# A change to a kernel

A Trainium2 kernel in raw Bass. Each change is traced through the code before it is run; then its result is given, and at the end why.

## The inputs

From the reference program:

~~~python
D_MODEL = 1024
BATCH = 1
SEQ = 256
DEPTH = 2
N_MIXERS = 2
ROPE_THETA = 500000.0
ROT_DIM = 16
Q_BLOCK = 128
NORM_EPS = 1e-6
NEG_INF = -1e30
DA_HEAD_DIM = 64
DA_V_DIM = 2 * DA_HEAD_DIM
DA_HEADS = D_MODEL // DA_V_DIM
NSA_HEAD_DIM = 64
NSA_HEADS = D_MODEL // NSA_HEAD_DIM
NSA_KV_GROUPS = 2
NSA_HEADS_PER_GROUP = NSA_HEADS // NSA_KV_GROUPS
NSA_CMP_BLOCK = 32
NSA_CMP_STRIDE = 16
NSA_CMP_HIDDEN = 4 * NSA_HEAD_DIM
NSA_SEL_BLOCK = 64
NSA_TOP_N = 16
NSA_WINDOW = 512
NSA_FORCE = 1e4
NSA_IN_DIM = NSA_HEADS * NSA_HEAD_DIM + 6 * NSA_KV_GROUPS * NSA_HEAD_DIM + 3 * NSA_HEADS
MOE_GROUPS = 4
MOE_EXPERTS_PER_GROUP = 8
MOE_EXPERTS = MOE_GROUPS * MOE_EXPERTS_PER_GROUP
MOE_TOP_K = 2
MOE_HIDDEN = D_MODEL // 4
GRID_W = 64
ROPE_THETA_2 = 10000.0
EPS = 1e-6
PLE_DIM = 256
MLA_HEADS = 8
MLA_Q_LORA = 256
MLA_KV_LORA = 128
MLA_NOPE = 64
MLA_ROPE = 32
MLA_V = 64
GLA_HEADS = 4
GLA_DK = 64
GLA_DV = 128
GLA_GATE_RANK = 16
GLA_GATE_NORM = 16.0
GLA_CHUNK = 64
def setup_inputs(seed=0):
    out = dict(first_inputs(seed))
    for name, value in second_inputs(seed + 1).items():
        if name != "x":
            out[name + "_2"] = value
    return out
def setup_inputs(seed=0):
    import zlib
    import numpy as np
    out = dict(_drawn_inputs(seed))
    spreads = {}
    factors = {'diff_lambda': 6.576,
     'diff_subln_g': 3.99,
     'nsa_cmp_pos': 8.0,
     'nsa_cmp_b1': 8.0,
     'moe_b_group': 8.0,
     'moe_b_expert': 6.658,
     'mla_q_norm_2': 8.0,
     'mla_kv_norm_2': 8.0,
     'gla_gate_w_fwd_2': 4.258,
     'gla_gate_b_fwd_2': 8.0,
     'gla_gate_w_bwd_2': 4.289,
     'gla_gate_b_bwd_2': 8.0,
     'gla_norm_2': 8.0,
     'gqa_q_norm_2': 8.0,
     'gqa_k_norm_2': 8.0,
     'ple_gate_b_2': 8.0}
    for name, (base, spread) in spreads.items():
        noise = np.random.default_rng([zlib.crc32(name.encode()), seed]).standard_normal(out[name].shape)
        drawn = base * np.exp(spread * noise) if base else spread * noise
        out[name] = __import__('jax').numpy.asarray(drawn.astype(out[name].dtype))
    for name, factor in factors.items():
        out[name] = (out[name] * factor).astype(out[name].dtype)
    return out
~~~

## The kernel

This version passes the check below. Parts that the changes do not touch are left out, as marked.

~~~python
import itertools
import math
from contextlib import ExitStack
import numpy as np
import concourse.bass as bass
from concourse import mybir
F32 = mybir.dt.float32
BF16 = mybir.dt.bfloat16
I32 = mybir.dt.int32
U32 = mybir.dt.uint32
ALU = mybir.AluOpType
ACT = mybir.ActivationFunctionType
AX = mybir.AxisListType.X
P = 128
T = 256
TT = T // P
D = 1024
C = D // P
# ... lines 19 to 21 left out
RING = 12
# ... lines 23 to 27 left out
NCMP = T // 16 - 1
E1, TOPK, E1_FF = 32, 2, 256
BLK = 32
E1_BLOCKS = (TOPK * T + E1 * (BLK - 1)) // BLK + 1
E1_GROUPS = E1_BLOCKS // 4
E1_FIXED = (0, 8, 16, 24)
E1_LATER = E1_GROUPS - 1
E1_PLACES = 4 * E1_LATER
# ... lines 36 to 50 stand in the diff
    return at
N_CONST = _layout()
N_FIRST = CONST["ones64"][0]
N_CST = CONST["eighth"][0]
# ... lines 55 to 61 left out
def shape_constants():
    c = np.zeros((P, N_CONST), np.float32)
    def put(name, a):
        at, n = CONST[name]
        c[:a.shape[0], at:at + n] = a
    def rotation(size, base, half, parts):
        r = np.zeros((P, P), np.float32)
        for b in range(base, parts, size):
            for i in range(half):
                r[b + half + i, b + i] = -1.0
                r[b + i, b + half + i] = 1.0
        return r
    i = np.arange(P)
    put("ident", np.eye(P, dtype=np.float32))
    put("ones", np.ones((P, P), np.float32))
    put("mean", np.full((P, P), 1.0 / D, np.float32))
    put("ones64", (i[:, None] // 64 == i[None, :] // 64).astype(np.float32))
    put("rot64", rotation(64, 0, 32, P))
    put("before", (i[:, None] < i[None, :]).astype(np.float32))
    same = i[:, None] // 64 == i[None, :] // 64
    put("tri_f", (same & (i[:, None] <= i[None, :])).astype(np.float32))
    put("tri_b", (same & (i[:, None] >= i[None, :])).astype(np.float32))
# ... lines 84 to 90 stand in the diff
    put("bump", np.broadcast_to(np.where(own < 0, BLK, 0).astype(np.float32), (P, E1)))
    put("first", np.broadcast_to(np.where(own < 0, -BLK, BLK * (E1_AWAY + own)).astype(np.float32), (P, E1)))
    put("spill", np.broadcast_to(np.where(own < 0, 0, -BLK - BLK * (E1_AWAY + own)).astype(np.float32), (P, E1)))
# ... lines 94 to 100 stand in the diff
        axis = rot_dim // 2
        inv = (np.float32(10000.0) ** (-np.arange(0, axis, 2, dtype=np.float32) / np.float32(axis))).astype(np.float32)
        ang = np.concatenate([row[:, None] * inv, col[:, None] * inv], axis=-1)
        return np.cos(ang).astype(np.float32).T, np.sin(ang).astype(np.float32).T
    cos, sin = axial(32)
    cm, sm = np.ones((96, T), np.float32), np.zeros((96, T), np.float32)
    cm[64:96], sm[64:96] = np.tile(cos, (2, 1)), np.concatenate([-sin, sin])
    put("cos_m", cm)
    put("sin_m", sm)
    cos, sin = axial(64)
    put("cos_g", np.tile(cos, (4, 1)))
    put("sin_g", np.tile(sin, (4, 1)))
    put("eighth", (np.arange(48)[None, :] - 16 == i[:, None] // 8).astype(np.float32))
    put("mod8", (np.arange(C)[None, :] == i[:, None] % 8).astype(np.float32))
    put("fold", (i[:, None] % 32 == np.arange(2 * NCMP)[None, :]).astype(np.float32))
    end = np.arange(NCMP) * 16 + 31
    put("cmp_ok", np.concatenate([(end[None, :] <= (i + P * tt)[:, None]) for tt in range(TT)], 1).astype(np.float32))
    put("cmp_bd", ((i[:, None] % 32 // 16 == np.arange(2)[None, :]) & (i[:, None] % 16 < NCMP)).astype(np.float32))
    inv = (np.float32(500000.0) ** (-np.arange(0, ROT_DIM, 2, dtype=np.float32) / np.float32(ROT_DIM))).astype(np.float32)
    turn = np.where(i % 64 < ROT_DIM // 2, -inv[i % 8], inv[i % 8])
    put("inv_freq", np.where(i % 64 < ROT_DIM, turn, 0.0).astype(np.float32)[:, None])
    return c
def program(nc, A, out):
    ctx = ExitStack()
    with ctx:
        sems = {}
        def S(name):
            if name not in sems:
                sems[name] = ctx.enter_context(nc.semaphore(name))
            return sems[name]
        def sb(name, shape, dt=F32):
            return ctx.enter_context(nc.sbuf_tensor(name, shape, dt))
        ps = ctx.enter_context(nc.psum_tensor("ps", [P, 8, 512], F32))
        ring = sb("ring", [P, RING, SLOT])
        cst = sb("cst", [P, N_CST])
        xT = sb("xT", [P, C, T])
# ... lines 137 to 145 stand in the diff
        cosd = sb("cosd", [P, 2, T])
        identb = sb("identb", [P, P], BF16)
        trib = sb("trib", [P, P], BF16)
        colsA = sb("colsA", [P, 3, P])
        rows1b = sb("rows1", [P, 1100])
        rows1 = rows1b[0:1, :]
        wrb = sb("wr", [P, 2 * C * 52])
        gwb = sb("gw", [P, 2, T])
        extra = sb("extra", [P, 1536])
        cpad = extra[:, 1280:1536].rearrange("p (k n) -> p k n", k=C)
        mod = sb("mod", [P, 2, 48])
        modA = sb("modA", [P, 5, C])
        st = sb("st", [P, T])
        pn = sb("pn", [P, 512])
        rtmp = sb("rtmp", [P, 512])
        mx = sb("mx", [P, 2, 16])
# ... lines 162 to 175 stand in the diff
        eighth, mod8 = chunk_places[:, 0:48], chunk_places[:, 48:56]
        turned1 = rows1b[:, 1024:1040].rearrange("p (a k) -> p a k", a=2)
        turned2 = rows1b[:, 1040:1072].rearrange("p (a l k) -> p a l k", a=2, l=2)
        eps_col = misc[:, 63:64]
        def K(name, parts=P):
            at, n = CONST[name]
            return cst[0:parts, at:at + n]
        ident = K("ident")
# ... lines 184 to 191 stand in the diff
        Yg = qT[:, 0:4, :].rearrange("p c t -> p (c t)")
        hid2, hidT2 = hid, pb[:, :, :].rearrange("p b n -> p (b n)").rearrange("p (c s) -> p c s", s=P)
        Yg2 = hid2
        def halves(x):
# ... lines 196 to 202 stand in the diff
                  [vt[:, 0:1024], vt[:, 1024:2048]],
                  [tiles(qT, 0, 4), tiles(qT, 4, 4)],
                  [tiles(hT, 0, 4), tiles(hT, 4, 4)],
                  [extra[:, 0:1536], cst[:, CONST["cos_g"][0]:CONST["cos_g"][0] + 512]],
                  [pb[:, :, :].rearrange("p b n -> p (b n)"), tiles(kT, 0, 4)],
                  [tiles(kT, 4, 4), sqb[:, :]]]
# ... lines 209 to 214 left out
        sq = kT[:, :, :].rearrange("p c t -> p (c t)")
        rowsA = qT[:, 0:2, :].rearrange("p c t -> p (c t)")[:, 0:3 * P].rearrange("p (a n) -> p a n", a=3)
        posi = yT[:, 2, :].bitcast(I32)
# ... lines 218 to 231 left out
        R1, at = {}, 0
# ... lines 233 to 314 left out
        for which, off in (("s", 256), ("w", 512)):
# ... lines 316 to 409 left out
        for tt in range(TT):
# ... lines 411 to 561 left out
        def pn_columns(i, c, tt):
            first = next(b for b in pn_batch if i in b)[0] if i < 8 else 8
            at = 0
# ... lines 565 to 578 left out
        def step(kind, pairs, rows, first=True, last=True, out=None, scale=64 ** -0.5, coef=None, cmp=None):
# ... lines 580 to 599 left out
        for k, xs in st_span.items():
# ... lines 601 to 605 left out
        for k, xs in st_span.items():
# ... lines 607 to 636 left out
        at = [flat(qT)[:, 1024 * d:1024 * d + 1024].rearrange("p (a n) -> p a n", a=8) for d in range(2)]
        stt_ = [flat(kT)[:, 1024 * d:1024 * d + 1024].rearrange("p (c n v) -> p c n v", c=2, n=4) for d in range(2)]
        gE = [[vt[:, 0:512], vt[:, 512:1024], vt[:, 1024:1536]], [rt[:, 0:512], rt[:, 512:1024], scr[:, 0:512]]]
        kd = [v.rearrange("p (c t) -> p c t", c=2) for v in (vt[:, 1536:2048], scr[:, 512:1024])]
# ... lines 641 to 648 left out
        def rtv(first, n, parts=P, **kw):
            v = rt[0:parts, first:first + n]
            return v.rearrange("p (a n) -> p a n", **kw) if kw else v
        rt_lg = rtv(0, 72, a=TT)
        rt_g8, rt_m8, rt_oh4 = rtv(72, 16, a=TT), rtv(88, 16, a=TT), rtv(104, 8, a=TT)
        rt_le, rt_L = rtv(112, 64, a=TT), rtv(304, 64, a=TT)
# ... lines 655 to 676 stand in the diff
            for tt in range(TT):
                sp.dma_start(sq[:, 1024 * tt:1024 * tt + 1024], A["x"][0, P * tt:P * tt + P, :]).then_inc(S("x_in"), 16)
            def load(n, dst, src, wait=True):
                if n >= RING:
                    sp.wait_ge(S("slot_used"), n - RING + 1)
                sp.dma_start(dst, src).then_inc(S(f"slot{n % RING}"), 16)
# ... lines 683 to 720 left out
            def load_experts1(m):
# ... lines 722 to 724 left out
                def fixed(s):
                    n, (w, j) = n0 + s, divmod(s, 4)
                    sp.wait_ge(S("slot_used"), n - RING + 1)
                    sp.dma_start(ring[:, n % RING, :], srcs[w][m, E1_FIXED[j]]).then_inc(S(f"slot{n % RING}"), 16)
# ... lines 729 to 732 left out
                def routed(g, s, e, on):
                    n, w = n0 + 12 * g + s, s // 4
                    sp.wait_ge(S("slot_used"), n - RING + 1)
                    sp.dma_start(ring[:, n % RING, :], srcs[w][m, e], cond=on > 0).then_inc(S(f"slot{n % RING}"), 16)
                for s in range(12):
                    fixed(s)
                sp.wait_ge(S("ids_ready"), m + 1)
                for g in range(1, E1_GROUPS):
                    at = [block_at(g, j) for j in range(4)]
                    for s in range(12):
                        routed(g, s, *at[s % 4])
            def load_experts2(l):
# ... lines 745 to 756 left out
                def load_guests(gs):
                    for g in gs:
                        at = 0
                        for piece in guests[g]:
                            n = piece.shape[-1]
                            sp.dma_start(piece, rows(0, GUESTS[g])[:, at:at + n]).then_inc(S(f"guest{guest_batch(g)}"), 16)
# ... lines 763 to 781 left out
                sp.dma_start(hT[:, 0:2, :], A["p_2"][l, 0].rearrange("(a p) n -> p a n", p=P)).then_inc(S("p_in"), 16)
# ... lines 783 to 790 left out
                for half in range(2):
                    for s in range(44, 48):
                        n, cols = e2_slot[l, E2_GROUPS - 1, s], slice(1024 * half, 1024 * half + 1024)
                        if half == 0:
                            sp.wait_ge(S("slot_used"), n - RING + 1)
                        sp.dma_start(ring[:, n % RING, cols], rows(E2_GROUPS - 1, s)[:, cols])\
                            .then_inc(S(f"slot{n % RING}" if half else "first_halves"), 16)
# ... lines 798 to 824 left out
        def _(pe):
            mmul = nc.tensor.matmul
            def slot_in(n):
                pe.wait_ge(S(f"slot{n % RING}"), 16 * (n // RING + 1))
# ... lines 829 to 865 left out
            def pn_sums(b):
                for i in pn_batch[b]:
# ... lines 868 to 870 left out
                    for c in range(n // T):
                        for tt in range(TT):
                            for a in range(len(srcs)):
                                at = n * a + T * c + P * tt
# ... lines 875 to 877 left out
            def pn_spread(i):
# ... lines 879 to 882 left out
                for c in range(n // T):
                    for tt in range(TT):
                        for h in range(w):
                            at, m = pn_columns(i, c, tt).start + h, P // w
# ... lines 887 to 909 left out
            def norm(n):
                first = square_sum if n < 5 else mean_sum
# ... lines 912 to 939 left out
            def router_rows(m, bank, c0):
# ... lines 941 to 943 left out
                if m < 2:
                    mmul(ps[:, bank, c0:c0 + 36], K("ones", 1), rows1[0:1, RB0 + 36 * m:RB0 + 36 * m + 36],
                         start=False, stop=True)
                    for k in range(C):
                        r, at = 32 * (k // 2), 16 - 16 * (k % 2)
# ... lines 949 to 985 left out
            def ada_columns(xs, banks):
                pe.wait_ge(S("ada_evac"), 1 + xs[-1] + 1)
# ... lines 988 to 1015 left out
            def attention(name):
                xs = st_span[name]
# ... lines 1018 to 1102 left out
            def turn_heads(s):
# ... lines 1104 to 1106 left out
                for h, tt in itertools.product(range(2), range(TT)):
                    at = P * (2 * s + h)
                    last = tr(ps[:, 6 + s % 2, T * h + P * tt:T * h + P * tt + P], h_tok[:, tt, at:at + P])
                last.then_inc(S("pn_mm"), 1)
            def rank_of(sel, n, m):
                pe.wait_ge(S("sel_ready"), m + 1)
                mmul(ps[:, 5, 0:n], K("before"), sel[:, 0, :], start=True, stop=True)
                mmul(ps[:, 5, 64:64 + n], K("ones"), sel[:, 0, :], start=True, stop=False)
                return mmul(ps[:, 5, 64:64 + n], K("before"), sel[:, 1, :], start=False, stop=True)
            def route1(m):
                ada_part(ADA_FIRST + ADA_ROUTER[m], ps[:, 0, 0:T])
                idle_products(1, 4)
                sel = rt_sel(E1)
                pe.wait_ge(S("sel_ready"), m + 1)
                mmul(ps[0:32, 4, 320:321], sel[:, 0, :], K("ones")[:, 0:1], start=True, stop=False)
                mmul(ps[0:32, 4, 320:321], sel[:, 1, :], K("ones")[:, 0:1], start=False, stop=True)\
                    .then_inc(S("blocks_mm"), 1)
# ... lines 1124 to 1135 stand in the diff
            def route2(m):
                pe.wait_ge(S("aff_ready"), m - 1)
                for tt in range(TT):
                    last = tr(ps[0:E2, 5, 256 + P * tt:256 + P * tt + P], affL[:, 0, tt, 0:E2])
# ... lines 1140 to 1147 left out
            def gather():
                for k in range(C):
                    for tt in range(TT):
                        last = mmul(ps[:, 4 + k // 4, P * (k % 4):P * (k % 4) + P], h_tokk[:, tt, k, :],
# ... lines 1152 to 1154 left out
            def experts1(m):
                n0, ff, g0, x0 = slot_moe[m], E1_FF, E1_GROUPS * m, E1_HALVES * m
                def slot_of(g, s):
                    slot_in(n0 + 12 * g + s)
                    return ring[:, (n0 + 12 * g + s) % RING, :]
                def gather_first(half, bank):
                    for k in range(4 * half, 4 * half + 4):
                        for tt in range(TT):
                            last = mmul(ps[:, bank, P * (k % 4):P * (k % 4) + P], h_tokk[:, tt, k, :],
# ... lines 1164 to 1181 stand in the diff
                        w = [slot_of(g, 4 * a + j) for j in range(4)]
                        for k in range(C):
# ... lines 1184 to 1190 stand in the diff
                def scatter(g):
                    pe.wait_ge(S("e1_C"), g0 + g + 1)
                    for h in range(2):
                        pe.wait_ge(S(f"e1_Y{h}"), g0 + g + 1)
                        for c in range(4 * h, 4 * h + 4):
                            last = mmul(ps[:, 2 + c // 2, T * (c % 2):T * (c % 2) + T], Yg[:, P * c:P * c + P],
                                        Cgb[:, g % 2, :], start=(g == 0 and c % 2 == 0),
                                        stop=(g == E1_GROUPS - 1 and c % 2 == 1), skip_group_check=True)
                            if g == E1_GROUPS - 1 and c % 2:
                                last.then_inc(S("e1_y_mm"), 1)
                def hidden_T(g):
                    pe.wait_ge(S("e1_hid"), g0 + g + 1)
                    for c in range(2):
                        last = tr(ps[:, 6, P * c:P * c + P], hid[:, c:ff:2])
# ... lines 1205 to 1217 left out
                pe.wait_ge(S("e1_D"), E1_DISPATCHES * m + 1)
                gather_first(0, 0)
                gather_first(1, 6)
                for g in range(E1_GROUPS):
                    gate_up(g)
                    if g == 0:
                        pe.wait_ge(S("Lw_ready"), m + 1)
                        for a in range(4):
                            for tt in range(TT):
                                o0 = T * (a % 2) + P * tt
# ... lines 1228 to 1239 stand in the diff
                l = m - 2
                def slot_of(i, s):
                    if i == 0 and s in GUESTS:
# ... lines 1243 to 1247 left out
                    return halves(ring[:, e2_slot[l, i, s] % RING, :])
# ... lines 1249 to 1394 left out
            def gla_updates():
                await_need(pe, ("job", ev_gv[1]))
                pe.wait_ge(S("at_ready"), 2)
                for d in range(2):
                    for h in range(4):
                        c, half = h // 2, h % 2
# ... lines 1401 to 1446 left out
            mmul(ps[:, 7, 0:1], K("ones", 1), misc[0:1, 8:9], start=True, stop=True).then_inc(S("spread_mm"), 1)
# ... lines 1448 to 1543 left out
        def _(act):
            func = nc.scalar.activation
            chain = [0]
            def link(ins):
                chain[0] += 1
                ins.then_inc(S("act_chain"), 1)
                act.wait_ge(S("act_chain"), chain[0])
            def ada_row(x, bank):
                act.wait_ge(S("slot_used"), ada_slot(ADA_FIRST + x, 3) + 1)
                func(ada_rows[x], ps[:, bank, 0:T], ACT.Copy).then_inc(S("ada_evac"), 1)
# ... lines 1554 to 1620 left out
            def attention(name):
                xs = st_span[name]
# ... lines 1623 to 1684 left out
            def route1(m):
# ... lines 1686 to 1693 left out
                func(rt_c[:, 6:8], rt_c[:, 4:6], ACT.Exp).then_inc(S("e1_ready"), 1)
                tokens(m, 1)
                ada_row(ADA_ROUTER[m], 0)
            def route2(m):
                root(m)
                act.wait_ge(S("max_ready"), 2 * m + 2)
                for tt in range(TT):
                    last = func(affL[:, 0, tt, 0:E2], rt_lg[:, tt, 0:E2], ACT.Exp, bias=rt_c[:, tt:tt + 1],
                                accum_out=rt_c[:, 2 + tt:3 + tt])
# ... lines 1703 to 1705 left out
            def experts1(m):
                n0, ff, x0 = slot_moe[m], E1_FF, E1_HALVES * m
                def gathered_first(half, bank):
# ... lines 1709 to 1726 stand in the diff
                    act.wait_ge(S("slot_used"), n0 + 12 * g + 4)
                    func(sg[:, 0:ff], ps[:, 0, 0:ff], ACT.Silu).then_inc(S("e1_sg"), 1)
# ... lines 1729 to 1737 stand in the diff
            def experts2(m):
                l = m - 2
                def gathered(n):
                    for h in range(2):
                        act.wait_ge(S("xg_mm"), 2 * n - 1 + h)
                        for c in range(4):
                            by, add = gathered_gain(m, 4 * h + c)
                            last = func(xg[:, 4 * h + c, :], ps[:, 4 + h, P * c:P * c + P], ACT.Identity,
                                        scale=by, bias=add)
                        last.then_inc(S("xg_ready"), 1)
                gathered(E2_GROUPS * l + 1)
                for i in range(E2_GROUPS):
                    n = E2_GROUPS * l + i + 1
                    act.wait_ge(S("C_mm"), n)
                    func(Cg[:, :], ps[:, 6, 0:T], ACT.Copy).then_inc(S("C_ready"), 1)
                    if i == 1:
                        act.wait_ge(S("p_mm"), l + 1)
                        func(tiles(hT, 2, 2), ps[:, 7, :], ACT.Copy).then_inc(S("pT_ready"), 1)
# ... lines 1756 to 1764 left out
                    if final(l, i):
                        for which in range(2):
                            act.wait_ge(S("tail_mm"), which + 1)
                            func(tail_rows[which], psf(4, 2), ACT.Copy).then_inc(S("tail_rows"), 1)
                    act.wait_ge(S("slot_used"), e2_slot[l, i, 47] + 1)
                    for h in range(2):
                        func(Yg2[:, 512 * h:512 * h + 512], ps[:, 6 + h, :], ACT.Copy).then_inc(S(f"Y_ready{h}"), 1)
# ... lines 1772 to 1808 left out
            act.dma_start(posi, A["positions"].to_broadcast([P, T])).then_inc(S("others"), 16)
# ... lines 1810 to 1813 left out
            for a in range(4):
                func(pair_dst(xT, a), ps[:, a, :], ACT.Copy).then_inc(S("x_turned"), 1)
            squares(0)
            act.wait_ge(S("cols_mm"), 1)
            func(colsA[:, :, :].rearrange("p a n -> p (a n)"), ps[:, 4, 0:384], ACT.Copy).then_inc(S("cols_ready"), 1)
# ... lines 1819 to 1825 left out
            func(ada_rows01, ps[:, 0, :], ACT.Copy).then_inc(S("ada_evac"), 1)
# ... lines 1827 to 1836 left out
            for s in range(4):
                act.wait_ge(S("pn_mm"), s + 1)
                func(pair_dst(qT, s), ps[:, 6 + s % 2, :], ACT.Copy, scale=coef[:, 2:3]).then_inc(S("pn_sq"), 1)
# ... lines 1840 to 1856 left out
            func(vt[:, 0:512], ps[:, 7, :], ACT.Copy).then_inc(S("vt_ready"), 1)
            act.wait_ge(S("vt_mm"), 2)
            func(sc_rows.rearrange("p g t -> p (g t)"), ps[:, 6, :], ACT.Copy).then_inc(S("vt_ready"), 1)
# ... lines 1860 to 1905 left out
        def _(dve):
            V = nc.vector
            chain = [0]
            def link(ins):
                chain[0] += 1
                ins.then_inc(S("dve_chain"), 1)
                dve.wait_ge(S("dve_chain"), chain[0])
# ... lines 1913 to 2075 left out
            def attention(name, compress=None, weigh=None, turn=None):
                xs = st_span[name]
# ... lines 2078 to 2120 left out
            def route1(m):
# ... lines 2122 to 2129 left out
                V.tensor_scalar(rt_c[:, 0:2], rt_m8[:, :, 0], -1.0, None, ALU.mult).then_inc(S("max_ready"), 1)
# ... lines 2131 to 2138 left out
                lm = rt_le.rearrange("p a (g e) -> p a g e", g=4)
# ... lines 2140 to 2142 left out
                for tt in range(TT):
                    last = V.max(rt_m8[:, tt, :], rt_le[:, tt, :])
                link(last)
                for tt in range(TT):
                    last = V.max_index(i8[:, 1, tt, :], rt_m8[:, tt, :], rt_le[:, tt, :])
                V.tensor_tensor(rt_c[:, 4:6], rt_m8[:, :, 1], rt_m8[:, :, 0], ALU.subtract).then_inc(S("v10_ready"), 1)
                link(last)
                link(V.tensor_copy(rt_c[:, 10:14].rearrange("p (a t) -> p t a", a=2), i8[:, 1, :, 0:2]))
                link(V.tensor_tensor(rt_oh.rearrange("p b a n -> p (b a) n"),
                                     iota[:, 0:E1].rearrange("p (o n) -> p o n", o=1).to_broadcast([P, 4, E1]),
                                     rt_c[:, 10:14].rearrange("p (a o) -> p a o", o=1).to_broadcast([P, 4, E1]),
                                     ALU.is_equal))
                V.tensor_tensor(for_sel, rt_oh[:, 0, :, :], rt_oh[:, 1, :, :], ALU.add).then_inc(S("sel_ready"), 1)
                dve.wait_ge(S("blocks_mm"), 3 * m + 1)
# ... lines 2157 to 2170 stand in the diff
                over = rt_over.rearrange("p (o n) -> p o n", o=1).to_broadcast([P, TT, E1])
# ... lines 2172 to 2186 stand in the diff
                link(V.tensor_tensor(rt_new[:, 1:E1_PLACES], rt_count[:, 1:E1_PLACES], rt_count[:, 0:E1_PLACES - 1],
# ... lines 2188 to 2194 stand in the diff
                link(V.tensor_tensor(rt_c[:, 14:16], rt_c[:, 14:16], rt_c[:, 2:4], ALU.mult))
                link(V.reciprocal(Lw[:, 2, :], rt_c[:, 14:16]))
                V.tensor_tensor(Lw[:, 3, :], Lw[:, 2, :], rt_c[:, 6:8], ALU.mult).then_inc(S("Lw_ready"), 1)
# ... lines 2198 to 2202 left out
            def route2(m):
                deviation(m)
                logits(m)
                link(V.tensor_reduce(rt_c[:, 4:6], rt_lg[:, :, 0:E2], AX, ALU.max))
                V.tensor_scalar(rt_c[:, 0:2], rt_c[:, 4:6], -1.0, None, ALU.mult).then_inc(S("max_ready"), 1)
                dve.wait_ge(S("sum_ready"), 2 * m + 2)
                link(V.reciprocal(rt_c[:, 4:6], rt_c[:, 2:4]))
                for tt in range(TT):
                    last = V.tensor_scalar(affL[:, 0, tt, 0:E2], affL[:, 0, tt, 0:E2], rt_c[:, 4 + tt:5 + tt], None, ALU.mult)
# ... lines 2212 to 2217 left out
                V.tensor_scalar(rt_selT, rt_selT, 0.0, None, ALU.is_lt).then_inc(S("selT_ready"), 1)
                dve.wait_ge(S("sel_mm"), m - 1)
                sel = rt_sel(E2)
                V.tensor_copy(sel, ps[:, 5, 128:160].rearrange("p (a n) -> p a n", a=TT)).then_inc(S("sel_ready"), 1)
                dve.wait_ge(S("sel_ready"), m + 1)
# ... lines 2223 to 2238 stand in the diff
                                                  ALU.is_equal, ALU.add)
                last.then_inc(S("e1_D"), 1)
            def combine1(g):
                at = K("slot_col")[:, g:g + 1]
                link(V.scalar_tensor_tensor(rtmp[:, :], rows_of[:, 0, :], at, rows_of[:, 1, :], ALU.is_equal, ALU.mult))
                V.tensor_tensor(Cgb[:, g % 2, :], rtmp[:, 0:T], rtmp[:, T:2 * T], ALU.add).then_inc(S("e1_C"), 1)
# ... lines 2245 to 2250 stand in the diff
                    if (m, g) in LATE_ROUTER:
                        router_weights(LATE_ROUTER[m, g], 1, 256)
                    V.tensor_tensor(hid[:, 0:ff], sg[:, 0:ff], ps[:, 1, 0:ff], ALU.mult).then_inc(S("e1_hid"), 1)
                    dve.wait_ge(S("e1_hT_mm"), g0 + g + 1)
                    V.tensor_copy(hidT[:, 0:2, :].rearrange("p c s -> p (c s)"), ps[:, 6, 0:ff])\
                        .then_inc(S("e1_hidT"), 1)
                    if g == 0:
                        dve.wait_ge(S("lr_ready"), m + 1)
                        combine1(0)
# ... lines 2260 to 2268 stand in the diff
                    last = V.scalar_tensor_tensor(xT[:, c, :], ps[:, 2 + c // 2, T * (c % 2):T * (c % 2) + T],
                                                  mod[:, m, 40 + c:41 + c], xT[:, c, :], ALU.mult, ALU.add)
                    if c % 2:
                        last.then_inc(S("x_summed"), 1)
                dve.wait_ge(S("x_summed"), 4 * m + 4)
            def dispatch2(l, e):
                def blocks(x):
                    return x.rearrange("p (j s) -> p j s", j=4)
                def column(a, tt):
                    return affL[:, a, tt, e:e + 4].rearrange("p (j o) -> p j o", o=1).to_broadcast([P, 4, 32])
                io = iota[:, 1:33].rearrange("p (o s) -> p o s", o=1).to_broadcast([P, 4, 32])
                for tt in range(TT):
                    last = V.tensor_tensor(blocks(Dg[:, tt, :]), io, column(1, tt), ALU.is_equal)
                last.then_inc(S("D_ready"), 1)
                dve.wait_ge(S("D_ready"), E2_GROUPS * l + e // 4 + 1)
                for tt in range(TT):
                    last = V.tensor_tensor(blocks(DAg[:, tt, :]), blocks(Dg[:, tt, :]), column(0, tt), ALU.mult)
# ... lines 2286 to 2349 left out
            def gla_stage():
                for d in range(2):
                    dve.wait_ge(S("ln_ready"), d + 1)
                    V.scalar_tensor_tensor(la[d].rearrange("p a n -> p (a n)"), psf(4 + d), 0.0, lnb[d],
                                           ALU.min, ALU.subtract).then_inc(S("la_ready"), 1)
# ... lines 2355 to 2411 left out
            def spread_chunks(n):
                dve.wait_ge(S("late_params"), 16 * N_LATE)
                mask = mod8.rearrange("p (o j) -> p o j", o=1).to_broadcast([P, C, C])
                for a, v in enumerate((modA[:, n, :], mod[:, n // 2, 24 * (n % 2):24 * (n % 2) + 8])):
                    last = V.tensor_tensor(by_chunk[:, a, :, :], v.rearrange("p (k o) -> p k o", o=1)
                                           .to_broadcast([P, C, C]), mask, ALU.mult)
# ... lines 2418 to 2423 stand in the diff
            V.tensor_scalar(trib[:, :], K("before"), -NEG, None, ALU.mult)
            dve.wait_ge(S("others"), 32)
            lam = rows1[0:1, LAM0:LAM0 + 256].rearrange("p (a b d) -> p a b d", a=2, b=2)
            pr = rows1[0:1, 840:968].rearrange("p (a d) -> p a d", a=2)
            link(V.tensor_tensor(pr, lam[:, :, 0, :], lam[:, :, 1, :], ALU.mult))
            V.tensor_reduce(misc[0:1, 2:4], pr, AX, ALU.add).then_inc(S("lam_part"), 1)
# ... lines 2430 to 2498 left out
            link(V.tensor_scalar(rt[:, 400:430], K("cmp_ok"), NEG, -NEG, ALU.mult, ALU.add))
# ... lines 2500 to 2510 left out
            def mask_compressed():
# ... lines 2512 to 2517 left out
                V.tensor_tensor(PCf, PCf, rt[:, 440:472].rearrange("p (h o) -> p h o", o=1).to_broadcast([P, 32, NCMP]),
                                ALU.subtract).then_inc(S("sc_sub"), 1)
            def weigh_compressed():
# ... lines 2521 to 2530 left out
                V.tensor_tensor(PCf, PCf, rt[:, 480:512].rearrange("p (h o) -> p h o", o=1)
                                .to_broadcast([P, 32, NCMP]), ALU.mult).then_inc(S("pc_ready"), 1)
# ... lines 2533 to 2601 left out
~~~

## The check

Each version is built for the chip and then run in the instruction-level simulator with its race detector on. The run must end, and the outputs must be finite and agree with the reference within bounds. A version can fail by a data race, a semaphore race, a deadlock, NaN or inf, wrong values, a read of memory that it has not written, or a refusal by the build. The simulator fills memory that was never written with NaN and refuses most reads of bytes that still belong to an earlier tile.

## Change 1, to the kernel above

~~~diff
--- before.py
+++ after.py
@@ -36,15 +36,16 @@
 E1_AWAY = 64
 E2, E2_FF = 16, 1024
 E2_GROUPS = E2 // 4
-assert E1_BLOCKS % 4 == 0 and RING == 12
+PACKED = TOPK * T
+assert E1_BLOCKS % 4 == 0 and RING == 12 and E1_FIXED[0] == 0 and PACKED == 4 * P
 CONST = {}
 def _layout():
     at = 0
     for name, n in (("ident", P), ("ones", P), ("mean", P), ("before", P), ("inv_freq", 1),
-                    ("ones64", P), ("rot64", P), ("tri_b", P), ("iota", P), ("slots", 3 * P), ("tri_f", P),
-                    ("slot_col", E1_GROUPS), ("spill", E1), ("first", E1), ("bump", E1), ("limits", T // BLK), ("pair", E1_GROUPS // 2),
+                    ("ones64", P), ("rot64", P), ("iota", P), ("slots", P), ("tri_f", P), ("tri_b", P),
+                    ("slot_col", E1_GROUPS), ("spill", E1), ("first", E1), ("bump", E1), ("limits", T // BLK), ("step", 1),
+                    ("chunk", 4), ("fold", 2 * NCMP), ("cmp_ok", TT * NCMP), ("cmp_bd", 2),
                     ("cos_m", T), ("sin_m", T), ("cos_g", T), ("sin_g", T),
-                    ("fold", 2 * NCMP), ("cmp_ok", TT * NCMP), ("cmp_bd", 2),
                     ("eighth", 48), ("mod8", C)):
         CONST[name] = (at, n)
         at += n
@@ -84,7 +85,7 @@
     put("iota", np.broadcast_to(i.astype(np.float32), (P, P)))
     lane = BLK * E1_LATER * (i // BLK) + i % BLK
     fixed = BLK * (E1_AWAY + i // BLK) + i % BLK
-    put("slots", np.broadcast_to(np.concatenate([lane, lane + BLK, fixed]).astype(np.float32), (P, 3 * P)))
+    put("slots", np.broadcast_to(fixed.astype(np.float32), (P, P)))
     g = np.arange(E1_GROUPS)
     put("slot_col", np.where(g[None, :] == 0, fixed[:, None], lane[:, None] + BLK * (g[None, :] - 1)).astype(np.float32))
     own = np.array([E1_FIXED.index(e) if e in E1_FIXED else -1 for e in range(E1)])
@@ -94,7 +95,9 @@
     limits = np.broadcast_to((BLK * np.arange(T // BLK)).astype(np.float32), (E1, T // BLK)).copy()
     limits[list(E1_FIXED), 0] = 2 * T
     put("limits", limits)
-    put("pair", np.broadcast_to((2 * BLK * np.arange(E1_GROUPS // 2)).astype(np.float32), (P, E1_GROUPS // 2)))
+    put("chunk", np.broadcast_to((P * np.arange(4)).astype(np.float32), (P, 4)))
+    second = np.append(np.where(own < 0, 0, BLK), 0).astype(np.float32)
+    put("step", (second[1:] - second[:-1])[:, None])
     t = np.arange(T)
     def axial(rot_dim):
         row, col = (t // 64).astype(np.float32), (t % 64).astype(np.float32)
@@ -137,9 +140,10 @@
         hT = sb("hT", [P, C, T])
         qT = sb("qT", [P, C, T])
         kT = sb("kT", [P, C, T])
-        vt = sb("vt", [P, 2048])
+        both = sb("both", [P, 2 * 2048 + BLK])
+        vt = both[:, 0:2048]
+        yT = both[:, 2048:4096].rearrange("p (c t) -> p c t", c=C)
         oT = sb("oT", [P, C, T])
-        yT = sb("yT", [P, C, T])
         sqb = sb("sqb", [P, 1024])
         pb = sb("pb", [P, 2, 512])
         ptb = sb("ptb", [P, 2, 512])
@@ -162,14 +166,14 @@
         coef = sb("coef", [P, 8])
         gates = sb("gates", [P, TT, 48])
         rt = sb("rt", [P, 1100])
-        ids = sb("ids", [1, 2, E1_PLACES], I32)
+        ids = sb("ids", [1, 3, E1_PLACES], I32)
         Lw = sb("Lw", [P, 4, TT])
         affL = sb("affL", [P, 2, TT, E2 + 4])
         Dp = sb("Dp", [P, TT, 2 * P])
         Dg, DAg = Dp[:, :, 0:P], Dp[:, :, P:2 * P]
         Cgb = pn[:, :].rearrange("p (b t) -> p b t", b=2)
         Cg = Cgb[:, 0, :]
-        Lp = sb("Lp", [P, 2, TT, E1_GROUPS // 2])
+        Lp = sb("Lp", [P, 2, TT, 4])
         i8 = sb("i8", [P, 2, TT, 8], U32)
         misc = sb("misc", [P, 64])
         chunk_places = rows1b[:, 968:1024]
@@ -184,8 +188,10 @@
         iota = K("iota")
         h_tok = oT[:, :, :].rearrange("p c t -> p (c t)").rearrange("p (a d) -> p a d", a=TT)
         h_tokk = oT[:, :, :].rearrange("p c t -> p (c t)").rearrange("p (a k q) -> p a k q", a=TT, k=C)
-        xpair = [vt[:, :].rearrange("p (k s) -> p k s", k=C),
-                 yT[:, :, :].rearrange("p c t -> p (c t)").rearrange("p (k s) -> p k s", k=C)]
+        packed = both[:, 0:4096].rearrange("p (k s) -> p k s", k=C)
+        packed_from = bass.AP(packed.tensor, packed.offset, [list(packed.ap[0]), [PACKED, C], [1, PACKED + BLK]])
+        xblk = [hT[:, 4 * b:4 * b + 4, :].rearrange("p c t -> p (c t)").rearrange("p (k s) -> p k s", k=C) for b in range(2)]
+        Dk = [Dp[:, :, :], kT[:, 1:3, :]]
         rows_of = sqb[:, :].rearrange("p (a n) -> p a n", a=2)
         hid = kT[:, 0:4, :].rearrange("p c t -> p (c t)")
         hidT = kT[:, 4:8, :].rearrange("p c t -> p (c t)").rearrange("p (c s) -> p c s", s=P)
@@ -196,7 +202,8 @@
             return [x[:, 512 * a:512 * a + 512] for a in range(x.shape[-1] // 512)]
         def tiles(x, c0, n):
             return x[:, c0:c0 + n, :].rearrange("p c t -> p (c t)")
-        const4 = CONST["slots"][0], CONST["cos_m"][0]
+        const4 = CONST["slots"][0], CONST["slots"][0] + 512
+        assert const4[1] + 512 <= CONST["cos_g"][0]
         guests = [[tiles(yT, 0, 4), tiles(yT, 4, 4)],
                   [tiles(cosd, 0, 2), wrb[:, 0:512], rows1b[:, 0:1024]],
                   [tiles(gwb, 0, 2), rtmp[:, :]] + [cst[:, at:at + 512] for at in const4],
@@ -655,22 +662,19 @@
         rt_oh = rt[:, 176:304].rearrange("p (b a n) -> p b a n", b=2, a=TT)
         rt_c, rt_e, rt_t8 = rtv(432, 20), rtv(452, 8), rtv(460, 8, 32)
         rt_t8b = rtv(1072, 16)
-        rt_nblk, rt_nblkB, rt_base, rt_cmp = rtv(468, 1, 32), rtv(470, P, 32), rtv(600, 35), rtv(640, E1_PLACES, 32)
+        rt_nblk, rt_nblkB, rt_base, rt_cmp = rtv(468, 1, 32), rtv(470, P, 32), rtv(600, 67), rtv(916, E1_PLACES, 32)
+        rt_done, rt_end, rt_shift, rt_countB = rtv(304, E1_PLACES, 32), rtv(350, 1, 32), rtv(352, 1, 32), rtv(690, P, 32)
+        rt_pos = rtv(1048, 4)
+        rt_ohat = rt[:, 690:818].rearrange("p (b a n) -> p b a n", b=2, a=TT)
         rt_rank, rt_over, rt_at = rtv(820, 64, a=TT), rtv(884, 32), rtv(980, 64, a=TT)
         rt_selT, rt_m8e = rtv(700, T, E2), rtv(960, 8, E2)
         rt_new, rt_count = rtv(700, E1_PLACES, 1), rtv(750, E1_PLACES, 1)
         def rt_sel(n):
             return rtv(368, TT * n, a=TT)
         D0 = st[:, :].rearrange("p (a n) -> p a n", a=TT)
-        E1_PAIRS = E1_GROUPS // 2
-        E1_HALVES = 2 + 2 * E1_PAIRS
-        E1_DISPATCHES = 1 + E1_PAIRS
+        E1_HALVES = 6
+        E1_DISPATCHES = 3
         LATE_ROUTER = {(0, 2): 2, (0, 4): 3}
-        def pair_slots(p):
-            return 2 * P if p < E1_PAIRS - 1 else P
-        def e1_gather_at(g):
-            p = (g + 1) // 2
-            return (p, (g + 1) % 2) if p < E1_PAIRS else None
         block = ctx.enter_context(nc.Block())
         @block.sync
         def _(sp):
@@ -1124,12 +1128,14 @@
                 rank_of(sel, E1, m).then_inc(S("rank_mm"), 1)
                 pe.wait_ge(S("blocks_ready"), 2 * m + 1)
                 mmul(ps[:, 4, 64:96], rt_nblkB, K("before")[0:32, 0:32], start=True, stop=True)
+                mmul(ps[:, 4, 99:131], rt_countB, K("before")[0:32, 0:32], start=True, stop=True)
                 mmul(ps[:, 4, 96:97], rt_nblkB, K("ones")[0:32, 0:1], start=True, stop=True)
                 mmul(ps[0:32, 4, 98:99], K("before")[0:32, 0:32], rt_nblk, start=True, stop=True)\
                     .then_inc(S("blocks_mm"), 1)
                 idle_products(1, 1)
                 pe.wait_ge(S("blocks_ready"), 2 * m + 2)
-                mmul(ps[0:1, 4, 256:256 + E1_PLACES], K("ones")[0:32, 0:1], rt_cmp, start=True, stop=True)\
+                mmul(ps[0:1, 4, 256:256 + E1_PLACES], K("ones")[0:32, 0:1], rt_cmp, start=True, stop=True)
+                mmul(ps[0:1, 4, 400:400 + E1_PLACES], rt_shift, rt_done, start=True, stop=True)\
                     .then_inc(S("blocks_mm"), 1)
                 ada_columns([ADA_ROUTER[m]], (5,))
                 idle_products(1, 5)
@@ -1164,18 +1170,16 @@
                                         D0[:, tt, :], start=(tt == 0), stop=(tt == 1))
                     last.then_inc(S("e1_xg_mm"), 1)
                 def gather_half(p, half, bank):
-                    if half == 0:
-                        pe.wait_ge(S("e1_D"), E1_DISPATCHES * m + p + 2)
-                    n = pair_slots(p)
                     for k in range(4 * half, 4 * half + 4):
                         for tt in range(TT):
-                            last = mmul(ps[:, bank + k % 4 // 2, T * (k % 2):T * (k % 2) + n], h_tokk[:, tt, k, :],
-                                        Dp[:, tt, 0:n], start=(tt == 0), stop=(tt == 1))
+                            last = mmul(ps[:, bank + k % 4 // 2, T * (k % 2):T * (k % 2) + T], h_tokk[:, tt, k, :],
+                                        Dk[p][:, tt, :], start=(tt == 0), stop=(tt == 1))
                     last.then_inc(S("e1_xg_mm"), 1)
                 def gate_up(g):
-                    xs = xpair[(g - 1) // 2 % 2 if g else 1]
-                    s0 = P * ((g - 1) % 2) if g else 0
-                    pe.wait_ge(S("e1_xg_ready"), x0 + (min(g + 3, E1_HALVES) if g else 1))
+                    if g:
+                        pe.wait_ge(S("e1_xs"), E1_LATER * m + g)
+                    else:
+                        pe.wait_ge(S("e1_xg_ready"), x0 + 1)
                     for a in range(2):
                         if a == 1 and (m, g) in LATE_ROUTER:
                             router_rows(LATE_ROUTER[m, g], 1, 256)
@@ -1184,7 +1188,7 @@
                             if g == 0 and a == 0 and k == 4:
                                 pe.wait_ge(S("e1_xg_ready"), x0 + 2)
                             for j in range(4):
-                                last = mmul(ps[32 * j:32 * j + 32, a, 0:ff], xs[:, k, s0 + 32 * j:s0 + 32 * j + 32],
+                                last = mmul(ps[32 * j:32 * j + 32, a, 0:ff], xblk[g % 2][:, k, 32 * j:32 * j + 32],
                                             w[j][:, ff * k:ff * k + ff], start=(k == 0), stop=(k == C - 1))
                                 if k == C - 1:
                                     last.then_inc(S("slot_used"), 1)
@@ -1228,12 +1232,18 @@
                                 last = mmul(ps[:, 2 + a // 2, o0:o0 + P], Lw[:, a, tt:tt + 1].to_broadcast([P, P]), ident,
                                             start=True, stop=True)
                         last.then_inc(S("lr_mm"), 1)
+                        pe.wait_ge(S("e1_D"), E1_DISPATCHES * m + 2)
                         gather_half(0, 0, 4)
                     if g:
                         scatter(g - 1)
                     hidden_T(g)
-                    if (at := e1_gather_at(g)) is not None:
-                        gather_half(*at, 0)
+                    if g == 0:
+                        gather_half(0, 1, 0)
+                        pe.wait_ge(S("e1_D"), E1_DISPATCHES * m + 3)
+                        pe.wait_ge(S("lr_ready"), m + 1)
+                        gather_half(1, 0, 2)
+                        pe.wait_ge(S("e1_xg_ready"), x0 + 3)
+                        gather_half(1, 1, 4)
                     down(g)
                 scatter(E1_GROUPS - 1)
             def experts2(m):
@@ -1709,18 +1719,23 @@
                     act.wait_ge(S("e1_xg_mm"), x0 + half + 1)
                     for c in range(4):
                         by, add = gathered_gain(m, 4 * half + c)
-                        last = func(xpair[1][:, 4 * half + c, 0:P], ps[:, bank, P * c:P * c + P],
+                        last = func(xblk[0][:, 4 * half + c, :], ps[:, bank, P * c:P * c + P],
                                     ACT.Identity, scale=by, bias=add)
                     last.then_inc(S("e1_xg_ready"), 1)
                 def gathered(p, half, bank):
                     act.wait_ge(S("e1_xg_mm"), x0 + 2 * p + half + 3)
-                    n = pair_slots(p)
                     for c in range(4):
                         k = 4 * half + c
                         by, add = gathered_gain(m, k)
-                        last = func(xpair[p % 2][:, k, 0:n], ps[:, bank + c // 2, T * (c % 2):T * (c % 2) + n],
+                        last = func(packed[:, k, T * p:T * p + T], ps[:, bank + c // 2, T * (c % 2):T * (c % 2) + T],
                                     ACT.Identity, scale=by, bias=add)
                     last.then_inc(S("e1_xg_ready"), 1)
+                def blocks(g):
+                    for j in range(4):
+                        q = E1_LATER * j + g - 1
+                        at = act.value_load(ids[0:1, 2, q:q + 1], min_val=0, max_val=PACKED)
+                        last = func(xblk[g % 2][:, :, 32 * j:32 * j + 32], packed_from[:, :, bass.ds(at, BLK)], ACT.Copy)
+                    last.then_inc(S("e1_xs"), 1)
                 gathered_first(0, 0)
                 gathered_first(1, 6)
                 for g in range(E1_GROUPS):
@@ -1729,9 +1744,12 @@
                     if g == 0:
                         act.wait_ge(S("lr_mm"), m + 1)
                         func(sqb[:, :], psf(2, 2), ACT.Copy).then_inc(S("lr_ready"), 1)
-                        gathered(0, 0, 4)
-                    if (at := e1_gather_at(g)) is not None:
-                        gathered(*at, 0)
+                        for p, half, bank in ((0, 0, 4), (0, 1, 0), (1, 0, 2), (1, 1, 4)):
+                            gathered(p, half, bank)
+                        act.wait_ge(S("e1_xg_ready"), x0 + E1_HALVES)
+                        act.wait_ge(S("ids_ready"), m + 1)
+                    if g + 1 < E1_GROUPS:
+                        blocks(g + 1)
                     act.wait_ge(S("slot_used"), n0 + 12 * g + 12)
                     for h in range(2):
                         func(Yg[:, 512 * h:512 * h + 512], ps[:, 6 + h, :], ACT.Copy).then_inc(S(f"e1_Y{h}"), 1)
@@ -2157,14 +2175,20 @@
                 link(V.tensor_copy(rt_c[0:32, 16:17], ps[0:32, 4, 320:321]))
                 link(V.tensor_scalar(rt_t8, K("limits", 32), rt_c[0:32, 16:17], None, ALU.is_lt))
                 link(V.tensor_reduce(rt_nblk, rt_t8, AX, ALU.add))
+                V.tensor_scalar(rt_countB, K("ones")[0:32, :], rt_c[0:32, 16:17], None, ALU.mult)
                 V.tensor_scalar(rt_nblkB, K("ones")[0:32, :], rt_nblk, None, ALU.mult).then_inc(S("blocks_ready"), 1)
+                link(V.scalar_tensor_tensor(rt_shift, rt_nblk, -float(BLK), rt_c[0:32, 16:17], ALU.mult, ALU.add))
+                link(V.tensor_tensor(rt_shift, rt_shift, K("step", 32), ALU.add))
                 dve.wait_ge(S("rank_mm"), m + 1)
+                V.tensor_copy(rt_le, ps[:, 5, 0:128].rearrange("p (a n) -> p a n", a=TT)[:, :, 0:E1])
                 link(V.tensor_tensor(rt_rank, ps[:, 5, 0:128].rearrange("p (a n) -> p a n", a=TT)[:, :, 0:E1],
                                      K("bump").rearrange("p (o n) -> p o n", o=1).to_broadcast([P, TT, E1]), ALU.add))
                 link(V.tensor_tensor(rt_at, rt_rank, K("first").rearrange("p (o n) -> p o n", o=1)
                                      .to_broadcast([P, TT, E1]), ALU.add))
                 dve.wait_ge(S("blocks_mm"), 3 * m + 2)
-                link(V.tensor_copy(rt_base, ps[:, 4, 64:99]))
+                link(V.tensor_copy(rt_base, ps[:, 4, 64:131]))
+                link(V.tensor_tensor(rt_end, rt_base[0:32, 34:35], rt_nblk, ALU.add))
+                V.tensor_scalar(rt_done, iota[0:32, 0:E1_PLACES], rt_end, None, ALU.is_ge)
                 V.tensor_scalar(rt_cmp, iota[0:32, 0:E1_PLACES], rt_base[0:32, 34:35], None, ALU.is_ge)\
                     .then_inc(S("blocks_ready"), 1)
                 link(V.scalar_tensor_tensor(rt_over, rt_base[:, 0:E1], float(BLK), K("spill"), ALU.mult, ALU.add))
@@ -2172,15 +2196,10 @@
                 link(V.scalar_tensor_tensor(rt_rank, rt_rank, float(BLK), over, ALU.is_ge, ALU.mult))
                 link(V.tensor_tensor(rt_at, rt_at, rt_rank, ALU.add))
                 for a in range(2):
-                    last = V.tensor_tensor(rt_oh[:, a, :, :], rt_oh[:, a, :, :], rt_at, ALU.mult)
+                    last = V.tensor_tensor(rt_ohat[:, a, :, :], rt_oh[:, a, :, :], rt_at, ALU.mult)
                 link(last)
-                link(V.tensor_reduce(Lw[:, 0:2, :], rt_oh, AX, ALU.add))
+                link(V.tensor_reduce(Lw[:, 0:2, :], rt_ohat, AX, ALU.add))
                 dispatch_first()
-                link(V.tensor_tensor(Lp[:, :, :, :].rearrange("p b a n -> p (b a) n"),
-                                     Lw[:, 0:2, :].rearrange("p b (a o) -> p (b a) o", o=1)
-                                     .to_broadcast([P, 2 * TT, E1_GROUPS // 2]),
-                                     K("pair").rearrange("p (o n) -> p o n", o=1)
-                                     .to_broadcast([P, 2 * TT, E1_GROUPS // 2]), ALU.subtract))
                 dve.wait_ge(S("blocks_mm"), 3 * m + 3)
                 V.tensor_scalar(ids[0:1, 0, :], ps[0:1, 4, 256:256 + E1_PLACES], -1.0, None, ALU.add)
                 link(V.tensor_copy(rt_count, ps[0:1, 4, 256:256 + E1_PLACES]))
@@ -2188,7 +2207,21 @@
                                      ALU.not_equal))
                 link(V.memset(rt_new[:, 0:E1_PLACES:E1_LATER], 1.0))
                 V.scalar_tensor_tensor(ids[0:1, 1, :], iota[0:1, 0:E1_PLACES], rt_base[0:1, 32:33], rt_new,
-                                       ALU.is_lt, ALU.mult).then_inc(S("ids_ready"), 1)
+                                       ALU.is_lt, ALU.mult)
+                link(V.scalar_tensor_tensor(rt_count, iota[0:1, 0:E1_PLACES], float(BLK), ps[0:1, 4, 400:400 + E1_PLACES],
+                                            ALU.mult, ALU.add))
+                V.tensor_scalar(ids[0:1, 2, :], rt_count, float(BLK), float(PACKED), ALU.add, ALU.min)\
+                    .then_inc(S("ids_ready"), 1)
+                link(V.tensor_tensor(rt_rank, rt_le,
+                                     rt_base[:, 35:67].rearrange("p (o n) -> p o n", o=1).to_broadcast([P, TT, E1]), ALU.add))
+                for a in range(2):
+                    last = V.tensor_tensor(rt_oh[:, a, :, :], rt_oh[:, a, :, :], rt_rank, ALU.mult)
+                link(last)
+                link(V.tensor_reduce(rt_pos.rearrange("p (b a) -> p b a", b=2), rt_oh, AX, ALU.add))
+                link(V.tensor_tensor(Lp[:, :, :, :].rearrange("p b a n -> p (b a) n"),
+                                     rt_pos.rearrange("p (b o) -> p b o", o=1).to_broadcast([P, 2 * TT, 4]),
+                                     K("chunk").rearrange("p (o n) -> p o n", o=1).to_broadcast([P, 2 * TT, 4]),
+                                     ALU.subtract))
                 dve.wait_ge(S("sum_ready"), 2 * m + 2)
                 dve.wait_ge(S("e1_ready"), m + 1)
                 link(V.tensor_scalar(rt_c[:, 14:16], rt_c[:, 6:8], 1.0, None, ALU.add))
@@ -2223,16 +2256,14 @@
                 dve.wait_ge(S("rank_mm"), m + 1)
                 rk = ps[:, 5, 0:128].rearrange("p (a n) -> p a n", a=TT)[:, :, 0:E2]
                 link(V.scalar_tensor_tensor(affL[:, 1, :, 0:E2], rk, 1.0, sel, ALU.add, ALU.mult))
-            def dispatch1(pair):
-                n = pair_slots(pair)
-                slots = K("slots")[:, 0:n]
-                for tt in range(TT):
-                    link(V.tensor_scalar(Dp[:, tt, 0:n], slots, Lp[:, 0, tt, pair:pair + 1], None, ALU.is_equal))
-                    last = V.scalar_tensor_tensor(Dp[:, tt, 0:n], slots, Lp[:, 1, tt, pair:pair + 1], Dp[:, tt, 0:n],
-                                                  ALU.is_equal, ALU.add)
+            def dispatch1(half):
+                for tt, c in itertools.product(range(TT), range(2)):
+                    d, n = Dk[half][:, tt, P * c:P * c + P], 2 * half + c
+                    link(V.tensor_scalar(d, iota, Lp[:, 0, tt, n:n + 1], None, ALU.is_equal))
+                    last = V.scalar_tensor_tensor(d, iota, Lp[:, 1, tt, n:n + 1], d, ALU.is_equal, ALU.add)
                 last.then_inc(S("e1_D"), 1)
             def dispatch_first():
-                fixed = K("slots")[:, 2 * P:3 * P]
+                fixed = K("slots")
                 for tt in range(TT):
                     link(V.tensor_scalar(D0[:, tt, :], fixed, Lw[:, 0, tt:tt + 1], None, ALU.is_equal))
                     last = V.scalar_tensor_tensor(D0[:, tt, :], fixed, Lw[:, 1, tt:tt + 1], D0[:, tt, :],
@@ -2245,6 +2276,7 @@
             def experts1(m):
                 n0, ff, g0, x0 = slot_moe[m], E1_FF, E1_GROUPS * m, E1_HALVES * m
                 dispatch1(0)
+                dispatch1(1)
                 for g in range(E1_GROUPS):
                     dve.wait_ge(S("e1_sg"), g0 + g + 1)
                     dve.wait_ge(S("slot_used"), n0 + 12 * g + 8)
@@ -2260,9 +2292,6 @@
                         dve.wait_ge(S("e1_C"), g0 + 1)
                     if g + 1 < E1_GROUPS:
                         combine1(g + 1)
-                    if g % 2 == 0 and g // 2 + 1 < E1_PAIRS:
-                        dve.wait_ge(S("e1_xg_mm"), x0 + g + 4)
-                        dispatch1(g // 2 + 1)
                 for c in range(C):
                     if c % 2 == 0:
                         dve.wait_ge(S("e1_y_mm"), 4 * m + c // 2 + 1)
@@ -2418,6 +2447,7 @@
                 last.then_inc(S("mod_ready"), 1)
             V.memset(affL[:, :, :, E2:E2 + 4], -1.0)
             V.memset(eps_col, EPS)
+            V.memset(both[:, 4096:4096 + BLK], 0.0)
             V.memset(cpad[:, :, :], 0.0).then_inc(S("zeroed"), 1)
             dve.wait_ge(S("consts"), 16)
             V.tensor_copy(identb[:, :], ident)
~~~

### Trace

1. The hunks in order.
 - Constants: `slots` shrinks to 128, `pair` goes, `step` and `chunk` arrive, and `tri_b`, `fold` and the `cmp` items move.
 - Buffers: `vt` and `yT` become views of `both`; `ids` gains a row; `Lp` is [P,2,TT,4].
 - Views: `packed`, `packed_from`, `xblk` (hT) and `Dk` (Dp, kT 1:3); `const4` moves.
 - rt: new places `rt_done`, `rt_end`, `rt_shift`, `rt_countB`, `rt_pos`, `rt_ohat`.
 - PE: two more products in bank 4; four half gathers at g=0 on banks 4-5, 0-1, 2-3, 4-5; `e1_xs` waits.
 - ACT: `gathered` into `packed`, then `blocks(g)` with a register offset.
 - DVE: counts, shifts, `ids` row 2, packed positions, both dispatches up front, and a memset of the tail of `both`.

2. Sizes. E1_BLOCKS = (512+992)//32+1 = 48, so there are 12 groups, E1_LATER = 11 and E1_PLACES = 44. `packed` is 8 x 512 = 4096 columns. `packed_from` has steps 512 and 1 with counts 8 and 544. Its furthest element is 7*512+512+31 = 4127, the last column of `both` (4128). Later dims stay inside the partition's row, as the Trainium skill on SBUF requires. For k<7 an offset of 512 reads the start of the next chunk, and for k=7 it reads the 32 columns zeroed by `V.memset(both[:, 4096:4096 + BLK], 0.0)`. No NaN enters there.

3. Does every packed column get a value? `ps[:, 4, 99:131]` = countB.T @ before gives the exclusive prefix of counts. `rt_base` is 67 wide, so `rt_base[:, 35:67]` is columns 99 to 130. The position is raw rank (`rt_le`) plus prefix. The 512 assignments fill 0..511 once each. `chunk` subtracts 0, 128, 256 and 384; `Dk[half]` column P*c uses n = 2*half+c, which matches `packed[:, k, T*p...]`.

4. Is the block start right? Place q of expert e needs prefix(e) + 32(q-start) + second(e), second being 32 for a fixed expert. Each shift is count - 32*nblk + second(e+1) - second(e). Summing over the finished experts e'<e gives prefix - 32*start + second(e) - 32, since expert 0 is fixed. Adding 32q and 32 gives the needed number. Fixed experts with count below 32 have nblk 0 and end = start, so they count as done too. Past the total, the sum is 32(q-total)+512, clipped to 512. `lane` slot 32q+i still pairs with row i of that block. Unassigned columns are finite and have zero combine weights. The values agree.

5. Overlaps in rt. `rt_countB` (690..817, 32 partitions) lies under `rt_ohat`: PE reads it before `blocks_mm` 3m+2, and DVE waits for that before writing `rt_ohat`. `rt_new` (700) and `rt_count` (750) lie there too, but the reduce of `rt_ohat` is linked before them. `rt_over` ends at 916, where `rt_cmp` begins, and that ends at 960; `rt_at` ends at 1044 and `rt_pos` is 1048..1051. `rt_done` sits in `rt_L` (304..367), which no printed line reads; any readers of it are in left-out lines.

6. DVE read-after-write. The Vector page says that the DRAIN after every DVE op does not make this safe. `rt_nblk`, `rt_shift`, `rt_base`, `rt_end`, `rt_count` and `rt_rank` are each linked before use. `rt_le` is unlinked but followed by linked instructions before its read. `rt_done` and `rt_cmp` read the linked `rt_end` and `rt_base`. `ids` row 2 carries `ids_ready`, after rows 0 and 1. The stt on column 400 has one PSUM tensor input, which is allowed.

7. PSUM bank 4 in routing. DVE copies `ps[:, 4, 64:131]` before raising `blocks_ready` to 2m+2; PE then writes 256..299 and 400..443, and the increment sits on the second product. DVE reads both after 3m+3. PE next uses bank 4 in `gather_half(0, 0, 4)`, behind `e1_D` 3m+2, issued after those reads. Bank 5's rank is read by both DVE instructions before `blocks_ready` 2m+2, hence before `ada_columns`.

8. Do the g=0 gathers collide with evacuations? After `hidden_T(0)` PE has `e1_hid`, which follows `e1_sg`, so banks 0 and 1 have been read and (0,1,0) may write them. Banks 2-3 hold the Lw rows; `lr_ready` closes that before (1,0,2). Banks 4-5 are reused after `e1_xg_ready` x0+3, the evacuation of (0,0). `gate_up(1)` waits for `e1_xs` 11m+1, which follows all four evacuations, so banks 0-1 are free; `scatter(0)` on banks 2-5 comes later still.

9. Counts. `e1_xg_mm` gains 2+4 = 6 per m, and ACT waits for x0+3,4,5,6 in PE's order. `e1_D` gains 1+2 = 3. `e1_xs` gains 11. The last trip is `blocks(11)`, met by `gate_up(11)` waiting for 11m+11. A cycle? ACT does silu, Lw rows, then gathers; PE needs `e1_hid` from DVE, which needs only `e1_sg` and `slot_used` +8. DVE's `lr_ready` wait needs nothing past `lr_mm`. No cycle.

10. xblk reuse. `blocks(g+1)` overwrites the buffer of `gate_up(g-1)`. ACT has waited for `slot_used` n0+12g+4, so a product of group g finished, and matmuls complete in order. At g=1, `blocks(2)` overwrites xblk[0] after group 0. ACT's read of its own `packed` writes is closed by `e1_xg_ready` x0+6, and its `value_load` by `ids_ready`.

11. Is hT or kT still live? `gathered_first` writes hT after a product that PE issues behind earlier uses by PE; tokens come from `h_tok` in oT. `hid[:, 0:256]` is kT tile 0 and hidT uses tiles 4-5, so tiles 1-2 are free. Whether `idle_products` or another engine reads hT there is left out.

12. Constants under guests. From `slots`, 384+12+96+8+1+4+62 = 567 columns precede `cos_m`, so 1024 columns end before `cos_g`, as asserted. `tri_b`, `fold` and the `cmp` items now join `tri_f` and `cos_m` under the guests. `iota`, used by `dispatch2`, stays outside. GLA takes both directions together and `tri_f` was already covered; the exact last use of `tri_b` is left out. The NSA items belong to an earlier mixer.

13. Weighing. Nothing printed fails. The riskiest new access is the register-offset read of `packed_from`; the clip at PACKED, the zeroed tail and the x0+6 wait close it. Residual risk lies in any left-out readers of hT, rt_L and tri_b. The forecast is that the version passes.

Verdict before the run: it passes the check (chance of passing: 77 in 100).

### Result

The version passed the check. It also gave the right result on a Trainium2 chip.

## Why change 1 passed

A near version failed with a data race:

~~~text
RaceCondition: Single-core race (core 0)
WRITE(rt) without proper synchronization with prior op READ(rt) which is PE instruction #742, but this WRITE is only synchronized with PE instructions through #740.
Prior Instruction I-5331 :  PE Matmult out=[dt.float32@ps_set+2147:[[4096, 128], [1, 32]]] in=[dt.float32@cst_set+384:[[2488, 32], [1, 32]], dt.float32@rt_set+700:[[1100, 32], [1, 128]]] start_tensor_calc=True stop_tensor_calc=True tile_size=(32, 128) tile_position=(0, 0) 
[cut]
~~~

From that version to this one (the hunks that bear on the fault; 2 others are left out):

~~~diff
--- before.py
+++ after.py
@@ -664,6 +664,7 @@
         rt_t8b = rtv(1072, 16)
         rt_nblk, rt_nblkB, rt_base, rt_cmp = rtv(468, 1, 32), rtv(470, P, 32), rtv(600, 67), rtv(916, E1_PLACES, 32)
-        rt_done, rt_end, rt_shift, rt_countB = rtv(304, E1_PLACES, 32), rtv(350, 1, 32), rtv(352, 1, 32), rtv(700, P, 32)
-        rt_ohat = rt[:, 700:828].rearrange("p (b a n) -> p b a n", b=2, a=TT)
+        rt_done, rt_end, rt_shift, rt_countB = rtv(304, E1_PLACES, 32), rtv(350, 1, 32), rtv(352, 1, 32), rtv(690, P, 32)
+        rt_pos = rtv(1048, 4)
+        rt_ohat = rt[:, 690:818].rearrange("p (b a n) -> p b a n", b=2, a=TT)
         rt_rank, rt_over, rt_at = rtv(820, 64, a=TT), rtv(884, 32), rtv(980, 64, a=TT)
         rt_selT, rt_m8e = rtv(700, T, E2), rtv(960, 8, E2)
~~~

The easiest break is in the scratch tile `rt`, where `rt_countB` must stay whole until PE has read it. DVE waits for `rank_mm` and then writes `rt_rank`, before its wait for `blocks_mm` 3m+2. That write is ordered after the rank products only. PE may still have to run the new product `mmul(ps[:, 4, 99:131], rt_countB, ...)`.

In this version `rtv(690, P, 32)` covers columns 690 to 817, and `rt_rank` starts at 820, so the early write misses it. `rt_base` ends at 666, so the lower side is free too.

The near version had `rtv(700, P, 32)`, columns 700 to 827, which shares 820 to 827 with `rt_rank` on partitions 0 to 31. The message names a Matmult reading `rt_set+700` with 128 columns and writing `ps_set+2147`, which is bank 4, column 99: the countB product, PE #742. The write was ordered only through #740, likely the last rank product, one before the 64:96 product. The writer is not named; it is likely the `rt_rank` add with `bump`.

The deciding rule comes from the message and the code: a write over bytes that another engine reads must wait for that read. On a chip the overlap could spoil the prefix for the last 8 output partitions (not run).

The trace in hindsight. The forecast was right. Step 5 came nearest to the deciding point: it places `rt_countB` at 690..817 and orders its reuse by `rt_ohat` behind `blocks_mm` 3m+2. It does not compare 817 with the start of `rt_rank` at 820, although `rt_rank` is written before that wait, so that margin, two free columns, was left unchecked. Step 13 ranked `packed_from` as the riskiest access; the near run failed at `rt` instead. One detail is false: step 11 gives hidT tiles 4-5 of kT, but `hidT[:, 0:2, :]` is 2 x 128 = 256 columns, which is tile 4 alone. Its conclusion that tiles 1-2 are clear of hid and hidT is unaffected. Steps 5, 11 and 12 left open later readers of `rt_L`, hT and `tri_b`; the pass shows no fault there in the simulator, and the chip gave the right result. Step 12's statements on GLA and on the NSA items rested on left-out lines.

To carry over. When a change adds a view to a shared scratch tile, compare its first and last column with every view written before the semaphore that marks its last cross-engine read, not only with the view that reuses its place.
